# A change to a kernel

A Trainium2 kernel in raw Bass. Each change is traced through the code before it is run; then its result is given, and at the end why.

## The inputs

From the reference program:

~~~python
D_MODEL = 1024
BATCH = 1
SEQ = 256
DEPTH = 2
GDN_HEADS = 4
GDN_DK = 64
GDN_DV = 64
GDN_QK_W = GDN_HEADS * GDN_DK
GDN_V_W = GDN_HEADS * GDN_DV
GDN_QKV_W = 2 * GDN_QK_W + GDN_V_W
GDN_CONV = 4
GDN_CHUNK = 64
S5_WIDTH = 256
S5_GROUP_CH = 16
S5_GROUPS = S5_WIDTH // S5_GROUP_CH
S5_STATE = 64
DIFF_HEADS = 4
DIFF_DQK = 64
DIFF_DV = 2 * DIFF_DQK
DIFF_QK_W = DIFF_HEADS * 2 * DIFF_DQK
DIFF_V_W = DIFF_HEADS * DIFF_DV
Q_BLOCK = 128
MIX_WIDTH = GDN_V_W + S5_WIDTH + DIFF_V_W
IN_SIZES = (GDN_QKV_W, GDN_V_W, GDN_HEADS, GDN_HEADS, S5_WIDTH, DIFF_QK_W, DIFF_QK_W, DIFF_V_W)
IN_WIDTH = sum(IN_SIZES)
PEER_HEADS = 8
PEER_DQ = 128
PEER_DHALF = PEER_DQ // 2
N_KEYS = 128
N_EXPERTS = N_KEYS * N_KEYS
PEER_TOPK = 16
PEER_BLOCK = 128
NORM_EPS = 1e-6
kernel_name = "hybrid_gdn_s5_diffattn_peer"
~~~

The reference program's inputs, by name, type and shape:

~~~text
x: float32 [1, 256, 1024]
norm1_g: float32 [2, 1024]
w_in: float32 [2, 1024, 2824]
gdn_conv_w: float32 [2, 4, 768]
gdn_a_log: float32 [2, 4]
gdn_dt_bias: float32 [2, 4]
gdn_norm_g: float32 [2, 64]
s5_lambda_re: float32 [2, 16, 64]
s5_lambda_im: float32 [2, 16, 64]
s5_b_re: float32 [2, 16, 64, 16]
s5_b_im: float32 [2, 16, 64, 16]
s5_c_re: float32 [2, 16, 16, 64]
s5_c_im: float32 [2, 16, 16, 64]
s5_d: float32 [2, 256]
s5_log_step: float32 [2, 16]
s5_glu_w: float32 [2, 256, 512]
s5_glu_b: float32 [2, 512]
diff_lq1: float32 [2, 64]
diff_lk1: float32 [2, 64]
diff_lq2: float32 [2, 64]
diff_lk2: float32 [2, 64]
diff_norm_g: float32 [2, 128]
w_out: float32 [2, 1024, 1024]
norm2_g: float32 [2, 1024]
peer_wq: float32 [2, 1024, 1024]
peer_keys: float32 [2, 8, 2, 128, 64]
peer_u: float32 [2, 16384, 1024]
peer_v: float32 [2, 16384, 1024]
final_g: float32 [1024]
~~~

## The kernel

This version passes the check below. Parts that the changes do not touch are left out, as marked.

~~~python
from contextlib import ExitStack
import numpy as np
import concourse.bass as bass
from concourse import mybir
P = 128
D = 1024
KT = D // P
SEQ = 256
TB = SEQ // P
DEPTH = 2
HEADS = 4
DK = 64
CONV = 4
QKV = 3 * HEADS * DK
CT = QKV // P
GROUPS, GCH, NSTATE = 16, 16, 64
MT = GROUPS * NSTATE // P
# ... lines 18 to 41 left out
NI = DEPTH * TB
# ... lines 43 to 46 left out
def fields(*pairs):
    at, out = 0, {}
    for name, n in pairs:
        out[name] = (at, at + n)
        at += n
    return out, at
COLS, NCOLS = fields(("g1", KT), ("conv", CT * CONV), ("lre", MT), ("lim", MT), ("lst", MT), ("dsk", 2),
                     ("wab", KT * 8), ("bre", 2 * P), ("bim", 2 * P), ("cre", MT * 32), ("cim", MT * 32),
                     ("glu", 2 * 512))
HELD_COLS = COLS["cre"][0]
ROWS, NROWS = fields(("alog", HEADS), ("dt", HEADS), ("gng", DK), ("lq1", 64), ("lk1", 64), ("lq2", 64),
                     ("lk2", 64), ("dng", DV2), ("glb", 512), ("laminit", 1), ("lamrest", 1),
# ... lines 59 to 65 left out
        self.sem, self.per = sem, per
    def __call__(self, i, k):
        return self.sem, i * self.per + k
def place(i, slot):
    return slot if i != 1 else 2 + (slot - 32) * 117.0 / 88.0
class Stages:
    def __init__(self, *parts):
        self.parts = [[part, 0.0] for part in parts]
    def advance(self, limit):
        while self.parts:
            part = min(self.parts, key=lambda one: one[1])
            if part[1] > limit:
                return
            part[1] = next(part[0], END)
def build(nc, x, w_blocks, cols_d, rows_d, keys_d, u_tab, v_tab, cst_d, fin_d, out):
    with ExitStack() as ctx:
        _build(nc, ctx, x, w_blocks, cols_d, rows_d, keys_d, u_tab, v_tab, cst_d, fin_d, out)
def _build(nc, ctx, x, w_blocks, cols_d, rows_d, keys_d, u_tab, v_tab, cst_d, fin_d, out):
    def sb(name, shape, dt=F32):
        return ctx.enter_context(nc.sbuf_tensor(name, shape, dt))[(slice(None),) * len(shape)]
    def signal(name, per=1):
        return Signal(ctx.enter_context(nc.semaphore(name)), per)
    def bc(a, shape):
        return a.broadcast_to(shape)
    h = sb("h", [P, TB, D])
    hn = sb("hn", [P, D])
    hnT = sb("hnT", [P, KT, P])
    cst = sb("cst", [P, NCST])
    rows = sb("rows", [P, HELD_ROWS])
    cols = sb("cols", [P, HELD_COLS])
    keysT = sb("keysT", [P, PH, NKEY])
    scores = sb("scores", [P, PH, 2, NKEY])
    phase_c = sb("phase_c", [P, MT, P])
    phase_s = sb("phase_s", [P, MT, P])
    cz = sb("cz", [P, 3, MT, 32])
    raw = sb("raw", [P, CT, P + CONV - 1])
    keyT = sb("keyT", [P, 3, 2, P])
    zbuf = sb("zbuf", [P, 256])
    zg = sb("zg", [P, 256])
    vbuf = sb("vbuf", [P, TB, 512])
    kT = sb("kT", [P, HEADS, SEQ])
    uT = sb("uT", [P, 2, P])
    sbd = sb("sbd", [P, 2, P])
    gd = sb("gd", [P, 8 * 512])
# ... lines 110 to 116 stand in the diff
    def col(name):
        return cols[:, COLS[name][0]:COLS[name][1]]
    def row(name):
        return rows[:, ROWS[name][0]:ROWS[name][1]]
    def const(name):
        return cst[:, CST[name][0]:CST[name][1]]
    ident, tri, negT, negq, perm = const("ident"), const("tri"), const("negT"), const("negq"), const("perm")
    zeros, two0, qmask = const("zeros"), const("two0"), const("qmask")
    zq = cst[:, CST["zeros"][0]:CST["negq"][1]]
    lev = const("lev").rearrange("p (l i) -> p l i", l=LEVELS)
    iota = const("iota")
    def heads4(a):
        return a.rearrange("p (h i) -> p h i", h=HEADS)
    places = [gd[:, 512 * i:512 * i + 512] for i in range(8)]
    LT, QK, XM, ML0, ML1, TIT, dec, TI = (heads4(m) for m in places)
    ltqk = gd[:, 0:1024].rearrange("p (k h i) -> p k h i", k=2, h=HEADS)
    MLs = (ML0, ML1)
    convm = gd[:, 0:3072].rearrange("p (n i) -> p n i", n=CT * CONV)
    gbc = TI
    nat = raw.rearrange("p c t -> p (c t)")[:, 0:QKV]
    kb = hn[:, 0:256]
    qT = heads4(hn[:, 512:1024])
    qpT = gd[:, 1024:2048].rearrange("p (h t) -> p h t", h=PH)
    convd = keyT[:, :, :, :].rearrange("p k g t -> p (k g) t")
    s5b = [sa[:, 512 * i:512 * i + 512].rearrange("p (m r t) -> p m r t", m=2, r=2) for i in range(5)]
    s5y = sa[:, 2560:2816].rearrange("p (c t) -> p c t", c=2)
    s5w = sa[:, 2816:3072].rearrange("p (c t) -> p c t", c=2)
    gtmp = sa[:, 0:256]
    aos = sa[:, 0:512]
# ... lines 146 to 152 stand in the diff
    unew = zbuf
    def probs(t):
        return sa[:, 0:1024 * (t + 1)].rearrange("p (h m k) -> p h m k", h=HEADS, m=2)
    cand = sel[:, 0:512].rearrange("p (h a b) -> p h a b", h=2, a=TOPK)
    cand1 = sel[:, 0:512].rearrange("p (h n) -> p h n", h=2)
    scur2 = sel[:, 512:1024].rearrange("p (h a n) -> p h a n", h=2, a=2)
    cand2 = sel[:, 1024:1536].rearrange("p (h n) -> p h n", h=2)
    onehot = sel[:, 512:1536].rearrange("p (g k n) -> p g k n", g=4, k=TOPK)
    sm = [0]
# ... lines 162 to 168 stand in the diff
    pw = [(tiny(8), tiny(8)), (tiny(8), tiny(8))]
    carry = tiny(2 * MT).rearrange("p (r m) -> p r m", r=2)
    first = tiny(2 * MT).rearrange("p (r m) -> p r m", r=2)
    ab = tiny(8)
    tail = tiny(3 * CT).rearrange("p (c t) -> p c t", c=CT)
    beta, hbeta, gg, ga, gb_, ea, ngc, eg = (tiny(4) for _ in range(8))
    qkn, gss, dss = tiny(8), tiny(4), tiny(4)
    nlam, lsum = tiny(1), tiny(2)
    mx = tiny(8).rearrange("p (m h) -> p m h", m=2)
    zsum = tiny(8).rearrange("p (m h) -> p m h", m=2)
    rz = tiny(8).rearrange("p (m h) -> p m h", m=2)
    lrz = tiny(4)
    sv = tiny(64).rearrange("p (h a k) -> p h a k", h=2, a=2)
    si = tiny(64, U32).rearrange("p (h a k) -> p h a k", h=2, a=2)
    sif = tiny(64)
    tv = tiny(32).rearrange("p (h k) -> p h k", h=2)
    tp = tiny(32, U32).rearrange("p (h k) -> p h k", h=2)
    ab_u = tiny(64, U32)
    ab_f = tiny(64)
    eij = tiny(64)
    idf, idT = tiny(32), tiny(32)
    ids = [tiny(32, U32) for _ in range(2)]
    idv = [tiny(32, U32) for _ in range(3)]
    gate = tiny(32).rearrange("p (h k) -> p h k", h=2)
    gz, rgz = tiny(2), tiny(2)
# ... lines 194 to 199 stand in the diff
    xp = ps[:, 0:2, :].rearrange("p b n -> p (b n)")
    yp = ps[:, 2:4, :].rearrange("p b n -> p (b n)")
    hp = ps[:, 6:8, :].rearrange("p b n -> p (b n)")
# ... lines 203 to 209 stand in the diff
    v_in = [signal(f"v_in{s}") for s in range(VRING)]
    cst_ready = signal("cst_ready")
    sd_ready = signal("sd_ready", 2)
    rstd_ready = signal("rstd_ready")
    hn1_ready = signal("hn1_ready")
    hn2_ready = signal("hn2_ready")
    tr_done = signal("tr_done", 6)
    trT_ready = signal("trT_ready", 6)
    chunk_done = signal("chunk_done", NC)
    u_done = signal("u_done")
    fill_act = signal("fill_act", 6)
    convm_ready = signal("convm_ready")
    step_ready = signal("step_ready")
    half_angle = signal("half_angle")
    sines_ready = signal("sines_ready")
    tables_ready = signal("tables_ready")
    lam_sum = signal("lam_sum")
    lam_exp = signal("lam_exp")
# ... lines 228 to 237 left out
    y_done = signal("y_done", 4)
# ... lines 239 to 270 left out
    gout_done = signal("gout_done")
# ... lines 272 to 294 left out
    gelu_arg = signal("gelu_arg")
    gelu_tanh = signal("gelu_tanh")
    w_ready = signal("w_ready")
    v_used = signal("v_used")
    y_read = signal("y_read")
    pool_gate = signal("pool_gate")
    final_ss = signal("final_ss")
    final_ready = signal("final_ready")
    def rounds(i):
        return (3 * (i // 2),) if i % 2 == 0 else (3 * (i // 2) + 1, 3 * (i // 2) + 2)
    def round_heads(i, r):
        return (0, HEADS) if i % 2 == 0 else (2 * (r - 3 * (i // 2) - 1), 2)
    block = ctx.enter_context(nc.Block())
    @block.sync
# ... lines 309 to 319 stand in the diff
                sp.wait_ge(*sc_done(1, 2))
                params(1)
            for c, (name, half) in enumerate(CHUNKS):
                q = i * NC + c
                if q >= WRING:
                    sp.wait_ge(chunk_done.sem, q - WRING + 1)
                if name == "glu":
                    src = cols_d[i // TB, :, COLS["glu"][0]:COLS["glu"][1]]
                else:
                    src = w_blocks[(i // TB) * NB + BLOCKS.index(name), :, 1024 * half:1024 * half + 1024]
                sp.dma_start(wring[:, q % WRING, :, :].rearrange("p k c -> p (k c)"), src
                             ).then_inc(w_in[q % WRING].sem, 16)
# ... lines 332 to 337 stand in the diff
        sp.dma_start(g2, fin_d).then_inc(fin_in.sem, 16)
        sp.wait_ge(final_ready.sem, 1)
        sp.dma_start(out[0, 0:P, :], hn[:, :]).then_inc(out_done.sem, 16)
        sp.wait_ge(final_ready.sem, 2)
        sp.dma_start(out[0, P:2 * P, :], hnT[:, :, :].rearrange("p k t -> p (k t)")).then_inc(out_done.sem, 16)
        sp.wait_ge(out_done.sem, TB * 16)
    @block.tensor
    def _(pe):
        def mm(o, a, b, start=True):
            return nc.tensor.matmul(o, a, b, start=start, stop=True, skip_group_check=True)
        def turn(o, a):
            return nc.tensor.transpose(o, a, ident)
        def turn_mix(banks):
            for b, o in enumerate(banks):
# ... lines 352 to 370 left out
        def bu(i, j):
            r = slice(32 * j, 32 * j + 32)
            for m in range(2):
                for c, name in enumerate(("bre", "bim")):
                    ins = mm(M2[:, (2 * m + c) * P:(2 * m + c + 1) * P],
                             col(name).rearrange("p (c n) -> p c n", c=2)[r, m, :], uT[r, m, :])
            ins.then_inc(bu_done.sem, 1)
        def y_part(i, j):
            pe.wait_ge(*s5_ready(i, j + 1))
            A, B = s5b[3], s5b[4]
            for m in range(2):
                o = M2[32 * j:32 * j + 32, m * P:(m + 1) * P]
                mt = j + 4 * m
                mm(o, cz[:, 0, mt, :], A[:, m, 0, :])
                mm(o, cz[:, 1, mt, :], B[:, m, 1, :], False)
                mm(o, cz[:, 2, mt, :], A[:, m, 1, :], False)
                ins = mm(o, cz[:, 2, mt, :], B[:, m, 0, :], False)
            ins.then_inc(y_done.sem, 1)
# ... lines 389 to 401 left out
            for g in range(4):
                src = pr[:, g, 0, :] if i % 2 == 0 else pr[:, h0 + g // 2, 0, (g % 2) * P:(g % 2 + 1) * P]
                ins = turn(o[:, g * P:(g + 1) * P], src)
            ins.then_inc(pT_done.sem, 1)
        def mix(i):
            t, layer = i % 2, i // 2
            yield place(i, 36)
            pe.wait_ge(*hn1_ready(i, 1))
            if i > 0:
                pe.wait_ge(*sc_ready(i, 0))
            turn_mix((M0, M1))
            yield place(i, 38)
            pe.wait_ge(*trT_ready(i, 1))
            fill(i, "u", 0, M2, True)
# ... lines 416 to 422 stand in the diff
            for c in range(4):
                yield place(i, 40 + c)
                fill(i, f"qkv{c // 2}", c % 2, M0[:, 256 * (c // 2):256 * (c // 2) + 256], c == 0)
                if c == 1:
                    yield place(i, 41.5)
                    pe.wait_ge(*fill_act(i, 1))
                    bu(i, 0)
            yield place(i, 43.5)
            pe.wait_ge(*bu_ready(i, 1))
            bu(i, 1)
            for half in range(2):
                yield place(i, 44 + half)
                fill(i, "qkv2", half, M1[:, 0:256], True)
            yield place(i, 46)
# ... lines 437 to 526 left out
            if t == 1:
                yield place(i, 64)
                pe.wait_ge(*fill_act(i, 6))
                pe.wait_ge(sbd_ready.sem, layer + 1)
# ... lines 531 to 557 left out
            if t == 1:
                pe.wait_ge(inter_ready.sem, layer + 1)
# ... lines 560 to 568 left out
            ins.then_inc(gout_done.sem, 1)
            if t == 0:
                pe.wait_ge(kd_ready.sem, layer + 1)
# ... lines 572 to 576 left out
            if t == 0:
                pe.wait_ge(sbd_ready.sem, layer + 1)
# ... lines 579 to 614 left out
        def y_part_first(i):
            pe.wait_ge(*bu_ready(i, 2))
            if i % 2 == 0:
                pe.wait_ge(tables_ready.sem, i // 2 + 1)
# ... lines 619 to 626 left out
        def attention(i):
            t = i % 2
            rs = rounds(i)
            yield place(i, 66.8)
            pe.wait_ge(*yT_ready(i, 1))
            mm(M2, two0, row("glb"))
            w = chunk_in(i, "glu", 0)
            for k in range(2):
                ins = mm(M2, s5w[:, k, :], w[:, 2 * k:2 * k + 2, :].rearrange("p k c -> p (k c)"), False)
            ins.then_inc(chunk_done.sem, 1)
            yield place(i, 69)
            pe.wait_ge(*glu_out(i, 1))
            pe.wait_ge(*fill_act(i, 6))
            if t == 1:
                pe.wait_ge(inter_ready.sem, i // 2 + 1)
            scores_of(i, rs[0], *round_heads(i, rs[0]))
            if t == 1:
                yield place(i, 71.3)
                pe.wait_ge(att_exp.sem, rs[0] + 1)
                scores_of(i, rs[1], *round_heads(i, rs[1]))
                yield place(i, 74.3)
                pe.wait_ge(att_exp.sem, rs[1] + 1)
                turn_probs(i, rs[0], *round_heads(i, rs[0]), M3)
            yield place(i, 76.3)
            turn_probs(i, rs[-1], *round_heads(i, rs[-1]), M2)
            yield place(i, 78.2)
            pe.wait_ge(pT_ready.sem, rs[-1] + 1)
            for hd in range(HEADS):
                for kb_ in range(t + 1):
                    ins = mm(M3[:, hd * P:(hd + 1) * P], pT[:, hd * (t + 1) + kb_, :],
                             vbuf[:, kb_, hd * P:(hd + 1) * P], kb_ == 0)
            ins.then_inc(ao_done.sem, 1)
# ... lines 659 to 675 left out
        stages = Stages(mix(0), attention(0))
        stages.advance(END - 1)
        for n in range(NP + 1):
            if n % 4 == 0 and n < NP:
                b = n // 4
                stages = Stages(mix(b + 1), attention(b + 1)) if b + 1 < NI else Stages()
# ... lines 682 to 684 left out
                for half in range(2):
                    ins = mm(bank(half), perm, hn[:, 512 * half:512 * half + 512])
                ins.then_inc(xp_ready.sem, 1)
            for j in range(PAIR):
                if n > 0 and j % 4 == 3:
                    values(n - 1, j // 4)
                stages.advance(PAIR * (n % 4) + j)
            if n % 4 == 3:
                stages.advance(END - 1)
    @block.vector
    def _(dve):
        V = nc.vector
        fence = V.drain
        def add_y(b):
# ... lines 699 to 714 stand in the diff
            V.tensor_scalar(kk_, th, float(1.0 / (2.0 * np.pi)), magic, ALU.mult, ALU.add)
            fence()
            V.tensor_scalar(zz, xr, 1.0 / 128.0, None, ALU.mult)
            V.tensor_scalar(kk_, kk_, magic, None, ALU.subtract)
            fence()
            turn_parts = (6.28125, 0.0019340515136718750, 2.0 * np.pi - 6.28125 - 0.0019340515136718750)
            V.tensor_scalar(em1, zz, 1.0 / 9.0, 1.0, ALU.mult, ALU.add)
            for part in turn_parts:
                V.scalar_tensor_tensor(th, kk_, -float(part), th, ALU.mult, ALU.add)
                fence()
            V.tensor_scalar(th, th, -float(np.float32(3.1415925)), float(np.float32(3.1415925)), ALU.max, ALU.min)
            fence()
            V.scalar_tensor_tensor(c2, th, -1.0, th, ALU.mult, ALU.max)
            V.tensor_scalar(s2, th, 0.5, None, ALU.mult)
            fence()
            V.tensor_scalar(c2, c2, -0.5, float(np.float32(np.pi / 2)), ALU.mult, ALU.add).then_inc(half_angle.sem, 1)
            yield 6
            for n in range(8, 0, -1):
                V.tensor_tensor(em1, em1, zz, ALU.mult)
                fence()
                if n > 1:
                    V.tensor_scalar(em1, em1, 1.0 / n, 1.0, ALU.mult, ALU.add)
                    fence()
            yield 8
            for _ in range(7):
                V.scalar_tensor_tensor(em1, em1, 2.0, em1, ALU.add, ALU.mult)
                fence()
            V.tensor_scalar(mag, em1, 1.0, None, ALU.add)
            dve.wait_ge(sines_ready.sem, layer + 1)
# ... lines 744 to 751 stand in the diff
            V.tensor_tensor(t2, t2, t1, ALU.add)
            V.tensor_tensor(aim, mag, sin1, ALU.mult)
            fence()
            V.tensor_tensor(are, em1, pw[0][0], ALU.mult)
            V.reciprocal(t2, t2)
# ... lines 757 to 766 stand in the diff
            fence()
            V.tensor_tensor(kre, kre, t2, ALU.mult)
# ... lines 769 to 785 stand in the diff
                V.tensor_tensor(t0, pc, pc, ALU.mult)
                V.tensor_tensor(t1, psn, psn, ALU.mult)
                V.scalar_tensor_tensor(ns_, pc, 2.0, psn, ALU.mult, ALU.mult)
                fence()
                V.tensor_tensor(phase_c[:, :, n:2 * n], A, B, ALU.subtract)
                V.tensor_tensor(nc_, t0, t1, ALU.subtract)
                fence()
                V.tensor_tensor(A, phase_c[:, :, 0:n], psb, ALU.mult)
                V.tensor_tensor(B, phase_s[:, :, 0:n], pcb, ALU.mult)
                fence()
                V.tensor_tensor(phase_s[:, :, n:2 * n], A, B, ALU.add)
# ... lines 797 to 805 stand in the diff
            V.tensor_tensor(B2, cim, krb, ALU.mult)
            fence()
            V.tensor_tensor(cz[:, 0], A, B, ALU.subtract)
            V.tensor_tensor(cz[:, 1], B, A, ALU.subtract)
            V.scalar_tensor_tensor(cz[:, 2], A2, -1.0, B2, ALU.mult, ALU.subtract)
            V.drain().then_inc(tables_ready.sem, 1)
        def ssm(i, j):
            t = i % 2
            bub, R, A, B = s5b[j % 2], s5b[2], s5b[3], s5b[4]
            ph_c = bc(phase_c[:, j:MT:4, :][:, :, None, :], [P, 2, 2, P])
            ph_s = bc(phase_s[:, j:MT:4, :][:, :, None, :], [P, 2, 2, P])
            if t == 1 and j == 0:
                V.tensor_tensor(first[:, 0, :], carry[:, 0, :], pw[1][0], ALU.mult)
                V.tensor_tensor(first[:, 1, :], carry[:, 0, :], pw[1][1], ALU.mult)
                V.tensor_tensor(t0, carry[:, 1, :], pw[1][1], ALU.mult)
                V.tensor_tensor(t1, carry[:, 1, :], pw[1][0], ALU.mult)
                fence()
                V.tensor_tensor(first[:, 0, :], first[:, 0, :], t0, ALU.subtract)
                V.tensor_tensor(first[:, 1, :], first[:, 1, :], t1, ALU.add)
            dve.wait_ge(*bu_ready(i, j + 1))
            if j > 0:
                dve.wait_ge(*y_done(i, j))
            V.tensor_tensor(A, bub, ph_c, ALU.mult)
            V.tensor_tensor(B, bub, ph_s, ALU.mult)
            fence()
            V.tensor_tensor(R[:, :, 0, :], A[:, :, 0, :], B[:, :, 1, :], ALU.add)
            V.tensor_tensor(R[:, :, 1, :], A[:, :, 1, :], B[:, :, 0, :], ALU.subtract)
# ... lines 833 to 841 left out
            if t == 0:
                V.tensor_copy(carry[:, :, j:MT:4].rearrange("p r m -> p m r"), bub[:, :, :, P - 1])
            V.tensor_tensor(A, bub, ph_c, ALU.mult)
            V.tensor_tensor(B, bub, ph_s, ALU.mult)
# ... lines 846 to 854 left out
        def att_scales(i, r, h0, nh):
# ... lines 856 to 858 left out
            V.tensor_scalar(lrz[:, h0:h0 + nh], rz[:, 1, h0:h0 + nh], nlam, None, ALU.mult)
# ... lines 860 to 863 left out
            for hd in range(h0, h0 + nh):
                V.scalar_tensor_tensor(pr[:, hd, 0, :], pr[:, hd, 0, :], rz[:, 0, hd:hd + 1], pr[:, hd, 1, :],
                                       ALU.mult, ALU.add)
            V.drain().then_inc(pd_ready.sem, 1)
        def heads64(a):
            return a.rearrange("p (h d) -> p h d", d=DK)
        def norm1(i):
            dve.wait_ge(*sd_ready(i, 1))
            V.reciprocal(rstd, rstd).then_inc(rstd_ready.sem, 1)
        def mix(i):
            t, layer = i % 2, i // 2
            rs = rounds(i)
            if i == 0:
                yield place(i, 1)
# ... lines 878 to 885 stand in the diff
            if i > 0:
                yield place(i, 34)
                norm1(i)
            yield place(i, 42)
            dve.wait_ge(*fill_act(i, 1))
            V.tensor_tensor(ga, ab[:, 0:4], row("dt"), ALU.add)
            fence()
            V.scalar_tensor_tensor(gb_, ga, -1.0, ga, ALU.mult, ALU.max)
            V.tensor_scalar(ga, ga, 0.0, None, ALU.max)
            V.drain().then_inc(a_pre.sem, 1)
            yield place(i, 44.3)
            dve.wait_ge(*a_ln(i, 1))
            V.tensor_tensor(ga, ga, gb_, ALU.add)
            V.tensor_scalar(hbeta, beta, 0.25, 0.25, ALU.mult, ALU.add)
# ... lines 900 to 918 left out
            for k in ssm(i, 2):
                yield place(i, 54 + k)
                if k < 2:
# ... lines 922 to 924 left out
                    V.scalar_tensor_tensor(heads64(zg), heads64(zg), 0.5, bc(row("gng")[:, None, :], [P, HEADS, DK]),
# ... lines 926 to 960 left out
            if t == 0:
                dve.wait_ge(state_done.sem, layer + 1)
# ... lines 963 to 981 left out
        def attention(i):
            t, layer = i % 2, i // 2
# ... lines 984 to 986 left out
            for half in range(2):
                V.scalar_tensor_tensor(s5y[:, half, :], uT[:, half, :], col("dsk")[:, half:half + 1], s5y[:, half, :],
# ... lines 989 to 994 left out
            if t == 1:
                yield place(i, 65.6)
                dve.wait_ge(inter_done.sem, layer + 1)
# ... lines 998 to 1001 left out
                V.tensor_tensor(nat[:, 512:768], nat[:, 512:768], inter0, ALU.subtract)
# ... lines 1003 to 1019 left out
                att_max_of(i, rs[1], *round_heads(i, rs[1]))
            yield place(i, 72.8)
            att_diff(i, rs[0], *round_heads(i, rs[0]))
            if t == 1:
                yield place(i, 73.8)
                att_scales(i, rs[1], *round_heads(i, rs[1]))
                yield place(i, 75.2)
                att_diff(i, rs[1], *round_heads(i, rs[1]))
            yield place(i, 80)
            dve.wait_ge(*ao_ss(i, 1))
            V.reciprocal(dss, dss).then_inc(dss_ready.sem, 1)
            yield place(i, 81.9)
            dve.wait_ge(*ao_scaled(i, 1))
            V.scalar_tensor_tensor(heads4(hn[:, 512:1024]), heads4(aos), row("lamrest"),
                                   bc(row("dng")[:, None, :], [P, HEADS, P]), ALU.mult, ALU.mult)
# ... lines 1035 to 1040 stand in the diff
            V.scalar_tensor_tensor(c, c, 1.0, o[:, 0:(hi - lo) * P].rearrange("p (c t) -> p c t", t=P), ALU.add,
                                   ALU.mult).then_inc(silu_ready.sem, 1)
        def top(n):
            b, lo, layer = n // 4, 2 * (n % 4), n // 8
            S = scores[:, lo:lo + 2, :, :]
            both = [(hd, a) for hd in range(2) for a in range(2)]
            yield
            dve.wait_ge(*sc_ready(b, 1 if lo < 4 else 2))
            for hd, a in both:
                V.max(sv[:, hd, a, 0:8], S[:, hd, a, :])
            yield
            fence()
            for hd, a in both:
                V.max_index(si[:, hd, a, 0:8], sv[:, hd, a, 0:8], S[:, hd, a, :])
            yield
# ... lines 1056 to 1086 left out
            V.tensor_tensor(gate, tv, bc(tv[:, :, 0:1], [P, 2, TOPK]), ALU.subtract).then_inc(top_ready.sem, 1)
# ... lines 1088 to 1110 left out
            off = float(layer * NEXP)
# ... lines 1112 to 1166 left out
        for value, what in ((EPS, eps), (4e-6 * DK, eps_q), (4e-6, eps_k)):
            V.memset(what, value)
        for m in range(2):
            V.memset(wmat[:, m, :], 0.0)
        V.memset(sbd[:, :, :], 0.0)
        dve.wait_ge(cst_in.sem, 16)
        V.tensor_copy(perm.rearrange("p (q i c) -> p q i c", q=4, i=8),
                      ident.rearrange("p (c i q) -> p q i c", c=4, i=8))
        V.tensor_scalar(two0, bc(ident[:, 0:1], [P, P]), 2.0, None, ALU.mult)
        V.tensor_reduce(qmask, ident.rearrange("p (q s) -> p q s", q=4), AX, ALU.add)
        V.tensor_scalar(const("lev"), const("lev"), -1.0, None, ALU.mult)
        V.drain().then_inc(cst_ready.sem, 1)
        stages = Stages(mix(0), attention(0))
        stages.advance(END - 1)
        for n in range(NP):
# ... lines 1182 to 1187 stand in the diff
                dot(n, j)
                if j == 0 and n > 0:
                    weights(n - 1)
                if 2 <= j < 23 and (2 * j) % 3 != 1:
                    next(choose, None)
                if j == 26 and n % 4 != 3:
                    gates(n + 1)
                if j == PAIR - 1:
                    gelu(n)
                stages.advance(PAIR * (n % 4) + j)
            if n % 4 == 3:
                stages.advance(END - 1)
        weights(NP - 1)
        for _ in final(1, hnT[:, :, :].rearrange("p k t -> p (k t)")):
            pass
    @block.scalar
    def _(act):
        S = nc.scalar
        def copy(dst, src, scale=1.0):
            return S.activation(dst, src, ACT.Copy, scale=scale)
        def turned(i, n, o, hn_tiles):
            act.wait_ge(*tr_done(i, n))
            copy(hnT[:, hn_tiles, :], o.rearrange("p (k t) -> p k t", k=4)).then_inc(trT_ready.sem, 1)
        def bu_copy(i, j):
            act.wait_ge(*bu_done(i, j + 1))
            if j >= 2:
                act.wait_ge(*s5_ready(i, j - 1))
            copy(s5b[j % 2], M2.rearrange("p (m r t) -> p m r t", m=2, r=2)).then_inc(bu_ready.sem, 1)
        def y_copy(i, j):
# ... lines 1217 to 1229 stand in the diff
        def att_exps(i, r, h0, nh):
            pr = probs(i % 2)
            nk = (i % 2 + 1) * P
            act.wait_ge(att_max.sem, r + 1)
            for m, o in enumerate((M2, M3)):
                for j in range(nh):
                    hd = h0 + j
                    S.activation(pr[:, hd, m, :], o[:, j * nk:(j + 1) * nk], ACT.Exp, bias=mx[:, m, hd:hd + 1],
                                 scale=DK ** -0.5, accum_out=zsum[:, m, hd:hd + 1])
            S.drain().then_inc(att_exp.sem, 1)
        def att_second(i, r, h0, nh):
            pr = probs(i % 2)
            act.wait_ge(att_rz.sem, r + 1)
            for hd in range(h0, h0 + nh):
# ... lines 1244 to 1251 left out
                s = slice(hd * width, (hd + 1) * width)
                copy(dst[:, s], src[:, s], scales[:, hd:hd + 1])
        def squares_of(dst, src, n, width, out_):
            for hd in range(n):
                at = slice(hd * width, (hd + 1) * width)
                S.activation(out_[:, at], src[:, at], ACT.Square,
                             accum_out=dst[:, hd:hd + 1])
        def norm_square(t, dst):
            S.activation(dst, h[:, t, :], ACT.Square, scale=1.0 / 32.0, accum_out=ss)
            S.drain()
            return S.activation(rstd, ss, ACT.Sqrt, bias=eps)
        def mix(i):
            t, layer = i % 2, i // 2
            rs = rounds(i)
# ... lines 1266 to 1275 stand in the diff
            if i >= TB:
                act.wait_ge(y_read.sem, i - 1)
            if i > 0:
# ... lines 1279 to 1302 stand in the diff
                    ins = copy(convm[:, n, :], ident, col("conv")[:, n:n + 1])
            S.drain().then_inc(convm_ready.sem, 1)
            yield place(i, 42.6)
            bu_copy(i, 0)
            yield place(i, 43)
            act.wait_ge(*a_pre(i, 1))
            S.activation(beta, ab[:, 4:8], ACT.Tanh, scale=0.5)
            S.activation(gb_, gb_, ACT.Exp, scale=-1.0)
            S.activation(ea, row("alog"), ACT.Exp)
            S.drain()
            S.activation(gb_, gb_, ACT.Ln, bias=1.0)
            S.drain().then_inc(a_ln.sem, 1)
            yield place(i, 44.2)
            act.wait_ge(*chunk_done(i, AT["qkv1", 1] + 1))
# ... lines 1317 to 1329 left out
            for hd in range(HEADS):
                S.activation(dec[:, hd, :], M3[:, hd * P:(hd + 1) * P], ACT.Exp,
                             bias=ngc[:, hd:hd + 1])
            S.activation(eg, ngc, ACT.Exp, scale=-1.0)
# ... lines 1334 to 1406 left out
            act.wait_ge(*gout_done(i, 1))
# ... lines 1408 to 1410 left out
            if t == 0:
                yield place(i, 86.5)
                act.wait_ge(state_done.sem, layer + 1)
# ... lines 1414 to 1439 left out
        def attention(i):
            t = i % 2
            rs = rounds(i)
            yield place(i, 65.8)
            act.wait_ge(*y_arg(i, 1))
            S.activation(s5w, s5w, ACT.Tanh, scale=GELU).then_inc(y_tanh.sem, 1)
            yield place(i, 67.3)
            act.wait_ge(*chunk_done(i, AT["glu", 0] + 1))
            S.activation(gtmp, M2[:, 256:512], ACT.Tanh, scale=0.25).then_inc(glu_tanh.sem, 1)
            yield place(i, 70.3)
            att_exps(i, rs[0], *round_heads(i, rs[0]))
            yield place(i, 71.8)
            att_second(i, rs[0], *round_heads(i, rs[0]))
            if t == 1:
                yield place(i, 72.7)
                att_exps(i, rs[1], *round_heads(i, rs[1]))
                yield place(i, 74.3)
                att_second(i, rs[1], *round_heads(i, rs[1]))
                yield place(i, 75)
                att_copy(i, rs[0], False, M3)
            yield place(i, 77)
            att_copy(i, rs[-1], True, M2)
            yield place(i, 79)
            act.wait_ge(*ao_done(i, 1))
            squares_of(dss, M3, HEADS, P, squares)
            S.drain()
            S.activation(dss, dss, ACT.Sqrt, scale=1.0 / DV2, bias=eps).then_inc(ao_ss.sem, 1)
            yield place(i, 81)
# ... lines 1468 to 1473 stand in the diff
                S.activation(gate[:, hd, :], gate[:, hd, :], ACT.Exp, accum_out=gz[:, hd:hd + 1])
            S.drain().then_inc(gexp_ready.sem, 1)
        def final(t):
            act.wait_ge(y_read.sem, 3 + t)
            norm_square(t, junk).then_inc(final_ss.sem, 1)
        def final_first():
            yield 33.5
            final(0)
        act.wait_ge(cst_in.sem, 16)
        act.wait_ge(cst_ready.sem, 1)
        stages = Stages(mix(0), attention(0))
        stages.advance(END - 1)
        for n in range(NP):
# ... lines 1487 to 1492 stand in the diff
                if j == PAIR - 1:
                    act.wait_ge(gelu_arg.sem, n + 1)
                    S.activation(gt, gt, ACT.Tanh, scale=GELU).then_inc(gelu_tanh.sem, 1)
                stages.advance(PAIR * (n % 4) + j)
            if n % 4 == 3:
                stages.advance(END - 1)
        final(1)
    @block.gpsimd
    def _(pool):
        def gather(dst, table, index, done):
            nc.gpsimd.indirect_dma_start(dst, None, table, bass.IndirectOffsetOnAxis(ap=index, axis=0)
                                         ).then_inc(done.sem, 16)
        for n in range(NP + 1):
            if n < NP:
# ... lines 1507 to 1521 left out
def kernel(**inputs):
# ... lines 1523 to 1532 left out
    def states(v):
        return v.reshape(L, MT, P).transpose(0, 2, 1)
# ... lines 1535 to 1538 left out
    put(cols, COLS, "g1", a["norm1_g"].reshape(L, KT, P).transpose(0, 2, 1))
    put(cols, COLS, "conv", a["gdn_conv_w"].reshape(L, CONV, CT, P).transpose(0, 3, 2, 1))
    put(cols, COLS, "lre", states(a["s5_lambda_re"]))
    put(cols, COLS, "lim", states(a["s5_lambda_im"]))
    put(cols, COLS, "lst", states(np.repeat(a["s5_log_step"][:, :, None], NSTATE, 2)))
    put(cols, COLS, "dsk", a["s5_d"].reshape(L, 2, P).transpose(0, 2, 1))
    put(cols, COLS, "wab", w_in[..., 1024:1032])
    for name, key in (("bre", "s5_b_re"), ("bim", "s5_b_im")):
# ... lines 1547 to 1551 left out
        put(cols, COLS, name, b.transpose(0, 2, 1, 3))
    for name, key in (("cre", "s5_c_re"), ("cim", "s5_c_im")):
        c = np.zeros((L, P, MT, 32), np.float32)
# ... lines 1555 to 1557 left out
        put(cols, COLS, name, c)
    put(cols, COLS, "glu", a["s5_glu_w"].reshape(L, 2, P, 512).transpose(0, 2, 1, 3))
# ... lines 1560 to 1565 left out
    put(rows, ROWS, "laminit", lam_init)
# ... lines 1567 to 1589 left out
~~~

## The check

Each version is built for the chip and then run in the instruction-level simulator with its race detector on. The run must end, and the outputs must be finite and agree with the reference within bounds. A version can fail by a data race, a semaphore race, a deadlock, NaN or inf, wrong values, a read of memory that it has not written, or a refusal by the build. The simulator fills memory that was never written with NaN and refuses most reads of bytes that still belong to an earlier tile.

## Change 1, to the kernel above

~~~diff
--- before.py
+++ after.py
@@ -110,7 +110,7 @@
     sa = sb("sa", [P, 3072])
     sel = sb("sel", [P, 1536])
     wmat = sb("wmat", [P, 2, 1056])
-    small = sb("small", [P, 1376])
+    small = sb("small", [P, 1408])
     uring = sb("uring", [P, URING, D])
     vring = sb("vring", [P, VRING, D])
     wring = sb("wring", [P, WRING, 4, BLK])
@@ -146,7 +146,10 @@
     squares = sa[:, 512:1024]
     pT = sa[:, 2048:3072].rearrange("p (g q) -> p g q", g=8)
     g2 = sa[:, 2048:3072]
-    c_out = sa[:, 1024:1536].rearrange("p (r m c) -> p r m c", r=2, m=MT)
+    def s5_outs(layer):
+        return sa[:, 1024:1536] if layer == 0 else gd[:, 2048:2560]
+    def s5_room(layer):
+        return sa[:, 1536:2560] if layer == 0 else gd[:, 3072:4096]
     junk = sa[:, 0:D]
     kd = kb
     inter0, inter1 = kb, uT[:, :, :].rearrange("p c t -> p (c t)")
@@ -162,7 +165,7 @@
     def tiny(n, dt=F32):
         a = sm[0]
         sm[0] += n
-        assert sm[0] <= 1376, sm[0]
+        assert sm[0] <= 1408, sm[0]
         return small[:, a:a + n] if dt == F32 else small[:, a:a + n].bitcast(dt)
     ss, rstd, eps, eps_q, eps_k = (tiny(1) for _ in range(5))
     (stp, xr, th, zz, em1, kk_, s2, c2, t0, t1, t2, sin1, cosm1, are, aim, kre, kim, mag) = (tiny(8) for _ in range(18))
@@ -194,6 +197,8 @@
     gh = [tiny(32) for _ in range(2)]
     dots, ge, gt, dh, pk, pkT = (tiny(32) for _ in range(6))
     jk = tiny(64)
+    poles = tiny(3 * MT)
+    lre, lim, lst = (poles[:, MT * k:MT * k + MT] for k in range(3))
     ps = ctx.enter_context(nc.psum_tensor("ps", [P, 8, 512], F32))
     def bank(i):
         return ps[:, i, :]
@@ -203,7 +208,8 @@
     M0, M1, M2, M3 = (bank(4 + i) for i in range(4))
     x_in = [signal(f"x_in{t}") for t in range(TB)]
     cst_in, fin_in, out_done = signal("cst_in"), signal("fin_in"), signal("out_done")
-    params_in = signal("params_in", 64)
+    params_in = signal("params_in", 48)
+    s5_in = signal("s5_in", 32)
     g2_in = signal("g2_in", 16)
     w_in = [signal(f"w_in{s}") for s in range(WRING)]
     u_in = [signal(f"u_in{s}") for s in range(URING)]
@@ -309,11 +315,15 @@
     def _(sp):
         def params(layer):
             sp.dma_start(cols[:, :], cols_d[layer, :, 0:HELD_COLS]).then_inc(params_in.sem, 16)
-            sp.dma_start(sa[:, 1024:1536], cols_d[layer, :, HELD_COLS:HELD_COLS + 512]).then_inc(params_in.sem, 16)
             sp.dma_start(rows[:, :], rows_d[layer, :, 0:HELD_ROWS]).then_inc(params_in.sem, 16)
             sp.dma_start(keysT[:, :, :].rearrange("p h n -> p (h n)"), keys_d[layer, :, :]).then_inc(params_in.sem, 16)
+        def s5_params(layer):
+            at = COLS["lre"][0]
+            sp.dma_start(poles, cols_d[layer, :, at:at + 3 * MT]).then_inc(s5_in.sem, 16)
+            sp.dma_start(s5_outs(layer), cols_d[layer, :, HELD_COLS:HELD_COLS + 512]).then_inc(s5_in.sem, 16)
         sp.dma_start(h[:, 0, :], x[0, 0:P, :]).then_inc(x_in[0].sem, 16)
         sp.dma_start(cst[:, 0:CST["perm"][0]], cst_d[:, 0:CST["perm"][0]]).then_inc(cst_in.sem, 16)
+        s5_params(0)
         params(0)
         for i in range(NI):
             if i == TB:
@@ -332,6 +342,9 @@
                 if (name, half) == ("out3", 1):
                     sp.wait_ge(*ao_done(i, 1))
                     sp.dma_start(g2, rows_d[i // TB, :, HELD_ROWS:NROWS]).then_inc(g2_in.sem, 16)
+                    if i == TB - 1:
+                        sp.wait_ge(*gout_done(i, 1))
+                        s5_params(1)
                 if q == 2 * WRING:
                     sp.dma_start(h[:, 1, :], x[0, P:2 * P, :]).then_inc(x_in[1].sem, 16)
         sp.wait_ge(hn2_ready.sem, NI)
@@ -416,7 +429,7 @@
             yield place(i, 39)
             pe.wait_ge(*trT_ready(i, 2))
             fill(i, "u", 1, M2, True)
-            pe.wait_ge(*params_in(layer, 64))
+            pe.wait_ge(*params_in(layer, 48))
             for k in range(KT):
                 ins = mm(M2[:, 256:264], hnT[:, k, :], col("wab").rearrange("p (k c) -> p k c", k=KT)[:, k, :], k == 0)
             ins.then_inc(u_done.sem, 1)
@@ -699,16 +712,25 @@
             t = b % 2
             dve.wait_ge(v_used.sem, 128 * (b + 1))
             V.tensor_tensor(h[:, t, :], h[:, t, :], yp, ALU.add).then_inc(y_read.sem, 1)
-        def tables(i):
-            layer = i // 2
-            dve.wait_ge(*params_in(layer, 64))
+        def lambdas(layer):
+            dve.wait_ge(*params_in(layer, 48))
             V.tensor_tensor_reduce(jk, row("lq1"), row("lk1"), 1.0, 0.0, ALU.mult, ALU.add, lsum[:, 0:1])
             fence()
             V.tensor_tensor_reduce(jk, row("lq2"), row("lk2"), 1.0, 0.0, ALU.mult, ALU.add, lsum[:, 1:2])
             V.drain().then_inc(lam_sum.sem, 1)
+        def lambda_difference(layer):
+            dve.wait_ge(lam_exp.sem, layer + 1)
+            V.tensor_tensor(nlam, lsum[:, 1:2], lsum[:, 0:1], ALU.subtract)
+            fence()
+            V.tensor_tensor(nlam, nlam, row("laminit"), ALU.subtract)
+        def tables(layer):
+            if layer > 0:
+                dve.wait_ge(*gout_done(TB - 1, 1))
+                dve.wait_ge(*y_done(TB - 1, 4))
+            dve.wait_ge(*s5_in(layer, 32))
             dve.wait_ge(step_ready.sem, layer + 1)
-            V.tensor_tensor(xr, col("lre"), stp, ALU.mult)
-            V.tensor_tensor(th, col("lim"), stp, ALU.mult)
+            V.tensor_tensor(xr, lre, stp, ALU.mult)
+            V.tensor_tensor(th, lim, stp, ALU.mult)
             fence()
             V.tensor_scalar(xr, xr, -80.0, 80.0, ALU.max, ALU.min)
             magic = 12582912.0
@@ -744,8 +766,8 @@
             V.scalar_tensor_tensor(sin1, s2, 2.0, c2, ALU.mult, ALU.mult)
             V.scalar_tensor_tensor(cosm1, s2, -2.0, s2, ALU.mult, ALU.mult)
             yield 10
-            V.tensor_tensor(t2, col("lre"), col("lre"), ALU.mult)
-            V.tensor_tensor(t1, col("lim"), col("lim"), ALU.mult)
+            V.tensor_tensor(t2, lre, lre, ALU.mult)
+            V.tensor_tensor(t1, lim, lim, ALU.mult)
             fence()
             V.tensor_scalar(pw[0][0], cosm1, 1.0, None, ALU.add)
             V.tensor_copy(pw[0][1], sin1)
@@ -757,10 +779,10 @@
             fence()
             V.tensor_tensor(are, are, cosm1, ALU.add)
             fence()
-            V.tensor_tensor(kre, are, col("lre"), ALU.mult)
-            V.tensor_tensor(t0, aim, col("lim"), ALU.mult)
-            V.tensor_tensor(kim, aim, col("lre"), ALU.mult)
-            V.tensor_tensor(t1, are, col("lim"), ALU.mult)
+            V.tensor_tensor(kre, are, lre, ALU.mult)
+            V.tensor_tensor(t0, aim, lim, ALU.mult)
+            V.tensor_tensor(kim, aim, lre, ALU.mult)
+            V.tensor_tensor(t1, are, lim, ALU.mult)
             fence()
             V.tensor_tensor(kre, kre, t0, ALU.add)
             V.tensor_tensor(kim, kim, t1, ALU.subtract)
@@ -769,17 +791,15 @@
             V.tensor_tensor(kim, kim, t2, ALU.mult)
             V.memset(phase_c[:, :, 0:1], 1.0)
             V.memset(phase_s[:, :, 0:1], 0.0)
-            dve.wait_ge(lam_exp.sem, layer + 1)
-            V.tensor_tensor(nlam, lsum[:, 1:2], lsum[:, 0:1], ALU.subtract)
-            fence()
-            V.tensor_tensor(nlam, nlam, row("laminit"), ALU.subtract)
+            room = s5_room(layer)
+            fence()
             n = 1
             while n < P:
                 yield 12 + 2 * n.bit_length()
                 pc, psn = pw[0] if n in (1, 4, 16, 64) else pw[1]
                 nc_, ns_ = pw[1] if n in (1, 4, 16, 64) else pw[0]
-                A = sa[:, 1536:2048].rearrange("p (m t) -> p m t", m=MT)[:, :, 0:n]
-                B = sa[:, 2048:2560].rearrange("p (m t) -> p m t", m=MT)[:, :, 0:n]
+                A = room[:, 0:512].rearrange("p (m t) -> p m t", m=MT)[:, :, 0:n]
+                B = room[:, 512:1024].rearrange("p (m t) -> p m t", m=MT)[:, :, 0:n]
                 pcb, psb = bc(pc[:, :, None], [P, MT, n]), bc(psn[:, :, None], [P, MT, n])
                 V.tensor_tensor(A, phase_c[:, :, 0:n], pcb, ALU.mult)
                 V.tensor_tensor(B, phase_s[:, :, 0:n], psb, ALU.mult)
@@ -797,9 +817,10 @@
                 fence()
                 n *= 2
             yield 28
+            c_out = s5_outs(layer).rearrange("p (r m c) -> p r m c", r=2, m=MT)
             cre, cim = c_out[:, 0], c_out[:, 1]
             krb, kib = bc(kre[:, :, None], [P, MT, 32]), bc(kim[:, :, None], [P, MT, 32])
-            A, B, A2, B2 = (sa[:, 1536 + k * 256:1792 + k * 256].rearrange("p (m c) -> p m c", m=MT) for k in range(4))
+            A, B, A2, B2 = (room[:, k * 256:k * 256 + 256].rearrange("p (m c) -> p m c", m=MT) for k in range(4))
             V.tensor_tensor(A, cre, krb, ALU.mult)
             V.tensor_tensor(B, cim, kib, ALU.mult)
             V.tensor_tensor(A2, cre, kib, ALU.mult)
@@ -878,8 +899,13 @@
                 norm1(i)
             if t == 0:
                 yield place(i, 2)
-                for k in tables(i):
+                lambdas(layer)
+            if i == 0:
+                for k in tables(layer):
                     yield place(i, k)
+            if t == 0:
+                yield place(i, 29)
+                lambda_difference(layer)
             if i >= TB:
                 yield place(i, 32.5)
                 add_y(i - TB)
@@ -1035,6 +1061,10 @@
         def level_mask(i, lv):
             dve.wait_ge(*x_done(i, lv - 2))
             V.tensor_tensor(MLs[lv % 2], LT, bc(lev[:, lv:lv + 1, :], [P, HEADS, P]), ALU.mult).then_inc(ml_ready.sem, 1)
+        def next_tables():
+            yield 76
+            for k in tables(1):
+                yield 74 + 1.2 * k
         def silu(i, lo, hi, o):
             dve.wait_ge(*conv_tanh(i, 1 if lo == 0 else 2))
             c = convd[:, lo:hi, :]
@@ -1182,6 +1212,8 @@
             if n % 4 == 0:
                 b = n // 4
                 stages = Stages(mix(b + 1), attention(b + 1)) if b + 1 < NI else Stages(final_first())
+                if b == 0:
+                    stages = Stages(mix(1), attention(1), next_tables())
             choose = top(n + 1) if n % 4 != 3 else iter(())
             next(choose, None)
             for j in range(PAIR):
@@ -1217,13 +1249,14 @@
             act.wait_ge(*y_done(i, j + 1))
             r = slice(32 * j, 32 * j + 32)
             copy(s5y[r, :, :], M2[r, 0:256].rearrange("p (c t) -> p c t", c=2)).then_inc(y_ready.sem, 1)
-        def tables_exp(i):
-            act.wait_ge(*params_in(i // 2, 64))
-            S.activation(stp, col("lst"), ACT.Exp).then_inc(step_ready.sem, 1)
-        def tables_sin(i):
-            act.wait_ge(lam_sum.sem, i // 2 + 1)
+        def tables_exp(layer):
+            act.wait_ge(*s5_in(layer, 32))
+            S.activation(stp, lst, ACT.Exp).then_inc(step_ready.sem, 1)
+        def lambdas(layer):
+            act.wait_ge(lam_sum.sem, layer + 1)
             S.activation(lsum, lsum, ACT.Exp).then_inc(lam_exp.sem, 1)
-            act.wait_ge(half_angle.sem, i // 2 + 1)
+        def tables_sin(layer):
+            act.wait_ge(half_angle.sem, layer + 1)
             S.activation(s2, s2, ACT.Sin)
             S.activation(c2, c2, ACT.Sin)
             S.drain().then_inc(sines_ready.sem, 1)
@@ -1266,10 +1299,8 @@
             if i == 0:
                 act.wait_ge(x_in[0].sem, 16)
             elif t == 0:
-                yield place(i, 1)
-                tables_exp(i)
                 yield place(i, 5)
-                tables_sin(i)
+                lambdas(layer)
             yield place(i, 33.5)
             if i == 1:
                 act.wait_ge(x_in[1].sem, 16)
@@ -1279,24 +1310,27 @@
                 act.wait_ge(xp_ready.sem, i)
             norm_square(t, hn[:, :]).then_inc(sd_ready.sem, 1)
             if i == 0:
-                tables_exp(i)
+                tables_exp(layer)
             yield place(i, 35)
             act.wait_ge(*rstd_ready(i, 1))
             copy(hn[:, :], h[:, t, :], rstd).then_inc(hn1_ready.sem, 1)
             yield place(i, 37)
-            act.wait_ge(*params_in(layer, 64))
+            act.wait_ge(*params_in(layer, 48))
             for b, o in enumerate((M0, M1)):
                 act.wait_ge(*tr_done(i, b + 1))
                 for k in range(4):
                     copy(hnT[:, 4 * b + k, :], o[:, k * P:(k + 1) * P], col("g1")[:, 4 * b + k:4 * b + k + 1])
                 S.drain().then_inc(trT_ready.sem, 1)
             if i == 0:
-                tables_sin(i)
+                lambdas(layer)
+                tables_sin(layer)
             yield place(i, 40)
             act.wait_ge(*u_done(i, 1))
             copy(uT[:, :, :], M2[:, 0:256].rearrange("p (c t) -> p c t", c=2))
             copy(ab, M2[:, 256:264])
             S.drain().then_inc(fill_act.sem, 1)
+            if t == 0 and layer > 0:
+                act.wait_ge(tables_ready.sem, layer + 1)
             for part in range(3):
                 yield place(i, 41 + 0.6 * part)
                 for n in range(8 * part, 8 * part + 8):
@@ -1468,6 +1502,11 @@
             act.wait_ge(*dss_ready(i, 1))
             heads(aos, M3, dss, P)
             S.drain().then_inc(ao_scaled.sem, 1)
+        def next_tables():
+            yield 75
+            tables_exp(1)
+            yield 81
+            tables_sin(1)
         def softmax(n):
             act.wait_ge(top_ready.sem, n + 1)
             for hd in range(2):
@@ -1487,6 +1526,8 @@
             if n % 4 == 0:
                 b = n // 4
                 stages = Stages(mix(b + 1), attention(b + 1)) if b + 1 < NI else Stages(final_first())
+                if b == 0:
+                    stages = Stages(mix(1), attention(1), next_tables())
             for j in range(PAIR):
                 if j == 24 and n % 4 != 3:
                     softmax(n + 1)
~~~

### Trace

1. Hunks in order.
- `small` grows from 1376 to 1408 columns and the assert in `tiny` follows.
- `c_out` becomes `s5_outs(layer)` and `s5_room(layer)`: layer 0 in `sa` as before, layer 1 in `gd[:, 2048:2560]` and `gd[:, 3072:4096]`.
- `poles` is a new 24-column tiny, cut into `lre`, `lim`, `lst`.
- `params_in` goes from 64 to 48 per layer; `s5_in` is new at 32.
- SP: `params` loses one DMA, `s5_params` has two; layer 1's are issued in block 1 after `out3` half 1.
- PE: one wait becomes 48.
- DVE: `tables` is split into `lambdas`, `lambda_difference` and `tables`; operands become `lre`/`lim`; layer 1's tables run in `next_tables` while pairs 0 to 3 run.
- ACT: `tables_exp`, `lambdas` and `tables_sin` are split; a `tables_ready` wait stands before `convm`; `next_tables` is added.

2. Does `tiny` fit? The first rows give 5+144=149, and `pw` gives 181. `carry` and `first` give 213, `ab` 221, `tail` 239, the eight fours 271. `qkn`, `gss`, `dss` give 287, and through `lrz` it is 318. `sv`, `si`, `sif` give 510, `tv` and `tp` 574, `ab_u`, `ab_f`, `eij` 766. `idf`/`idT` give 830, `ids` 894, `idv` 990, `gate` 1022, `gz`/`rgz` 1026. `gh` gives 1090, the six 1282, `jk` 1346, `poles` 1370. That is under 1408. The SBUF growth is 128 bytes per partition; the total cannot be formed from the printed lines.

3. Is `poles` filled under the right names? `COLS` lists lre, lim, lst next to each other, 8 columns each. `at:at + 3 * MT` is columns 32 to 55, matching the three slices. Source and destination are float32 DRAM to SBUF, so the sync queue may carry them.

4. Semaphore counts. `s5_in(0, 32)` is 32, two DMAs of 16. `s5_in(1, 32)` is 64. Could layer 1's increments fill layer 0's wait? They are issued after `gout_done(1, 1)`, value 2, long after PE passed `tables_ready`, which follows DVE's wait for 32. `params_in` gets three DMAs, 48; layer 1 waits for 96. Every printed waiter uses 48. Other uses, if any, are in left-out lines.

5. Start-up, layer 0. DVE: `lambdas(0)` increments `lam_sum`, then `tables(0)` waits for `step_ready`, raises `half_angle`, and later waits for `sines_ready`. ACT: `tables_exp(0)`, the norm copy, the transposes, `lambdas(0)`, then `tables_sin(0)`. ACT needs `lam_sum` and `half_angle`, both raised by DVE before its `sines_ready` wait. `lambda_difference` waits for `lam_exp`, raised earlier still. No cycle here.

6. Is the removed block in `tables` covered? The nlam code held a fence between the `phase_c` memset and the doubling loop. The new `fence()` after `room = s5_room(layer)` stands there, so the n=1 trip sees the memsets, `kre` and `kim`. `lsum` in layer 1 is rewritten by DVE after it had waited for `lam_exp` 1.

7. Does the layer-1 DMA into `gd[:, 2048:2560]` (ML1, also part of `convm`) hit a live reader? SP waits `ao_done(1)` and `gout_done` 2. PE's reads of `convm`, ML1, TIT and TI for block 1 serve the delta rule that ends in gout; the state update after it is under `if t == 0`, so block 1 has none. Their writers on ACT and DVE were waited for by PE. `qpT`, used later for the queries, is `gd[:, 1024:2048]`, disjoint. The delta-rule body itself is left out.

8. And the room `gd[:, 3072:4096]` (dec and TI)? Only DVE writes it in `tables(1)`, after `gout_done(TB - 1, 1)`. DVE's own reads of dec precede it in queue order, at mix(1) positions under 76.5.

9. Block 2 rewrites gd. ACT writes `convm` 0:3072, which overlaps `s5_outs(1)`. The added `act.wait_ge(tables_ready.sem, layer + 1)` waits for 2 after DVE's drain. `dec` follows in the same ACT stream. DVE's own gd writes follow its tables. This closes.

10. Are the older tables still in use when overwritten? `cz` is read by PE in block 1's `y_part`; DVE waits `y_done(1, 4)`, value 8, before anything. `phase_c` and `phase_s` are read in `ssm` by DVE itself. `pw[1]` is read in `ssm(1, 0)`, earlier on DVE; block 3 needs layer 1's value, which the n=64 trip leaves in `pw[1]`. `stp` is written by ACT at 75; DVE's old reads precede the `half_angle` that ACT awaited in layer 0.

11. Positions in the first group. mix(1) slot s sits at 2+(s-32)*117/88; slot 88 is 76.5, `ao_done` near slot 79 is 64.5. ACT `tables_exp(1)` at 75; DVE `tables(1)` begins at 76. ACT `tables_sin(1)` at 81. DVE yields 6, 8, 10 give 81.2, 83.6, 86; n=1 gives 14 → 90.8, n=8 gives 20 → 98, n=64 gives 26 → 105.2; 28 gives 107.6. All lie below 127, so they end in pair 3.

12. Deadlock? ACT at 75 waits on SP, which waits on PE's `ao_done` and `gout_done` of block 1, both served by earlier ACT and DVE slots. SP reaches `out3` half 1 as soon as an older ring slot is consumed. DVE at 76 waits for `step_ready` (ACT 75). ACT at 81 waits for `half_angle` (DVE 76). DVE's `sines_ready` wait comes in the body resumed at 83.6, after ACT's 81. In pair 2 position 81 is j=17, and ACT's `softmax` at j=24 and gelu at j=31 come after. No cycle.

13. Could other DVE work between yields clobber scratch? `t0` and `t1` also serve `ssm` of block 1, placed near slot 50, before 76. The printed interleaved work, `top` and the rest, uses `sel` and its own tinies. The yields at 8, in the loop and at 28 follow a fence; at 10 `sin1` is read only after the next fence.

14. Layer 1 in block 2. DVE `lambdas(1)` at slot 2 waits params 96, before any `col`/`row` read. ACT `lambdas` at 5 touches only `lsum`; `col("g1")` follows the 48 wait at 37. `lambda_difference` at 29 precedes the first `nlam` read in `att_scales`, and block 1's last read is earlier on DVE. PE's `y_part_first` still waits `tables_ready` 2.

15. Weighing. No fault is found in the printed lines. The riskiest new access is the DMA of layer 1's C matrices into ML1, closed by `sp.wait_ge(*gout_done(i, 1))`, with ACT's `tables_ready` wait guarding the far end. What remains is a late reader of gd or a `params_in` use in left-out lines. The forecast is that it passes.

Verdict before the run: it passes the check (chance of passing: 84 in 100).

### Result

The version passed the check. It also gave the right result on a Trainium2 chip.

## Why change 1 passed

A near version failed with a data race:

~~~text
RaceCondition: Single-core race (core 0)
READ(phase_c) without proper synchronization with prior op WRITE(phase_c) which is DVE instruction #72, but this READ is only synchronized with DVE instructions through #69.
Prior Instruction I-4561 : DVE Memset out=[dt.float32@phase_c_set:[[1024, 128], [128, 8]]] mode=Const constant=1065353216 
Current Instruction I-4563 : DVE TensorTensor out=[dt.float32@sa_set+1536:[[3072, 128], [64, 8]]] in=[dt.float32@phase_c_set:[[1024, 128], [128, 8]], dt.float32@small_set+149:[[1408, 128], [1, 8]]] op=AluOpType.mult 
~~~

From that version to this one:

~~~diff
--- before.py
+++ after.py
@@ -793,4 +793,5 @@
             V.memset(phase_s[:, :, 0:1], 0.0)
             room = s5_room(layer)
+            fence()
             n = 1
             while n < P:
~~~

The easiest place to break was the entry to the doubling loop in `tables`. The old block there, `V.tensor_tensor(nlam, lsum[:, 1:2], lsum[:, 0:1], ALU.subtract)`, `fence()`, and a second subtract, moved to `lambda_difference`. Its fence had also stood between `V.memset(phase_c[:, :, 0:1], 1.0)` and the loop's first read. The change puts `fence()` after `room = s5_room(layer)`.

The near version differs only by lacking that line. The message pairs the Memset I-4561 with the TensorTensor I-4563, `V.tensor_tensor(A, phase_c[:, :, 0:n], pcb, ALU.mult)` at n = 1. The offset `small_set+149` is `pw[0][0]`, and `sa_set+1536` is layer 0's room. The reader is synchronized only through DVE #69, but the write is #72. The `phase_s` memset and its read have the same gap, likely a second race; the message names only `phase_c`.

The deciding rule is in the message and in the Trainium skill's VectorE page: program order on that engine does not make a read after a write safe. The page says one intervening DVE op removed the staleness it measured. Here the `phase_s` memset intervenes and the checker still objects, so harm from the near version on a chip is unclear; no chip run of it is shown. The version with the fence was right on the chip.

The trace in hindsight. Step 6 decided it: it saw that the moved nlam block had held the needed fence, and it named the new one. No step states a falsehood. The recount agrees: `tiny` ends at 1370, and `pw` starts at 149, as the message prints.

Step 15 ranked the DMA into ML1 as riskiest, while the near version shows the fence to be the line whose loss fails. Step 8 does not name the room's first write: `next_tables` starts at 76, but the n=1 trip, which first writes the room, is at 90.8 (step 11), so a bound of 76.5 does put DVE's reads of dec first. Steps 7 and 8 rested on left-out delta-rule lines, and steps 2 and 4 left the SBUF total and unseen `params_in` uses open. The pass settles that space, waits and late gd readers raised no objection.

To carry over. When a block is moved out of a VectorE sequence, check whether a drain inside it also ordered its neighbours' writes and reads, and find the drain that now stands between them.
